# A change to a kernel

A Trainium2 kernel in raw Bass. Each change is traced through the code before it is run; then its result is given, and at the end why.

## The inputs

From the reference program:

~~~python
D_MODEL = 1024
BATCH = 1
SEQ = 256
DEPTH = 1
CHUNK = 64
EPS = 1e-6
GLA_HEADS = 4
GLA_DK = 128
GLA_DV = 128
GLA_LOWRANK = 16
GLA_TAU = 16.0
GLA_QK = GLA_HEADS * GLA_DK
GLA_V = GLA_HEADS * GLA_DV
SGU_GROUPS = 4
SGU_GROUP_DIM = 128
SGU_BLOCK = 128
SGU_W = SGU_GROUPS * SGU_GROUP_DIM
PEER_HEADS = 8
PEER_DKEY = 256
PEER_NKEYS = 128
PEER_TOPK = 16
PEER_EXPERTS = PEER_NKEYS * PEER_NKEYS
PEER_TOKEN_BLOCK = 128
IN_COLS = (GLA_QK, GLA_QK, GLA_V, GLA_V, GLA_LOWRANK, SGU_W, SGU_W, D_MODEL, D_MODEL)
IN_WIDTH = sum(IN_COLS)
ATTN_HEADS = 8
ATTN_QK_DIM = 32
ATTN_V_DIM = 2 * ATTN_QK_DIM
ATTN_WIDTH = ATTN_HEADS * ATTN_V_DIM
Q_BLOCK = 128
SSM_HEADS = 16
SSM_HEAD_DIM = 64
SSM_WIDTH = SSM_HEADS * SSM_HEAD_DIM
SSM_GROUPS = 2
SSM_HEADS_PER_GROUP = SSM_HEADS // SSM_GROUPS
SSM_STATE = 128
CONV_WIDTH = 4
CHUNK_2 = 128
MIX_WIDTH = ATTN_WIDTH + SSM_WIDTH
D_FF = 2816
Q_COLS = ATTN_HEADS * 2 * ATTN_QK_DIM
K_COLS = ATTN_HEADS * 2 * ATTN_QK_DIM
def setup_inputs(seed=0):
    out = dict(first_inputs(seed))
    for name, value in second_inputs(seed + 1).items():
        if name != "x":
            out[name + "_2"] = value
    return out
def setup_inputs(seed=0):
    import zlib
    import numpy as np
    out = dict(_drawn_inputs(seed))
    spreads = {}
    factors = {'gla_norm_g': 7.925,
     'sgu_ln_g': 11.824,
     'sgu_ln_b': 11.82,
     'sgu_b': 8.311,
     'lambda_q1_2': 8.0,
     'lambda_k1_2': 6.248,
     'lambda_k2_2': 45.925,
     'attn_subln_g_2': 3.068,
     'conv_b_2': 3.429,
     'ffn2_post_g_2': 3.571,
     'norm2_g': 2.829}
    for name, (base, spread) in spreads.items():
        noise = np.random.default_rng([zlib.crc32(name.encode()), seed]).standard_normal(out[name].shape)
        drawn = base * np.exp(spread * noise) if base else spread * noise
        out[name] = __import__('jax').numpy.asarray(drawn.astype(out[name].dtype))
    for name, factor in factors.items():
        out[name] = (out[name] * factor).astype(out[name].dtype)
    return out
~~~

## The kernel

This version passes the check below. Parts that the changes do not touch are left out, as marked.

~~~python
import math
from contextlib import ExitStack
import concourse.bass as bass
from concourse import mybir
P = 128
T, D = 256, 1024
NT, NK = T // P, D // P
RING = 3
PART = 1024
ITEM = 2 * PART
NBUF = 3
EPS = 1e-6
GLA_H, GLA_TAU, CH = 4, 16.0, 64
LOWR = 16
# ... lines 15 to 20 stand in the diff
AT_H, AT_D, AT_V = 8, 32, 64
LAMBDA_INIT = 0.8 - 0.6 * math.exp(0.0)
# ... lines 23 to 29 left out
EXP0 = 2 * len(PANELS1)
FFA0 = EXP0 + P
FFI = 3 * NF // 2
MIX0 = FFA0 + FFI
RAW2 = MIX0 + 2 * 8
# ... lines 35 to 41 stand in the diff
S_FFA = S_EXP + 2 * P
S_MIX = S_FFA + 3 * NF
S_XB, S_ZZ = S_MIX + 12, S_MIX + 24
S_WM = S_MIX + 32
S_FFB = S_WM + 8
S_END = S_FFB + 3 * NF
# ... lines 48 to 56 left out
_parts, _counted = 0, 0
# ... lines 58 to 90 left out
def _wide(name, count, order=range(4)):
# ... lines 92 to 106 left out
assert _parts == S_EXP
for _n in range(EARLY):
# ... lines 109 to 115 stand in the diff
_part(other=("a_used", P - 1)), _part(main="ex3")
_use(*[(f"ex{i}", "dve") for i in range(4)])
# ... lines 118 to 138 left out
assert _parts == S_WM
_wide("wm", 8)
assert _parts == S_FFB
FFB_COUNT = _counted
# ... lines 143 to 149 stand in the diff
           ("xs", 4), ("bm", 1), ("pt", 6), ("att", 2), ("ssm", 4), ("ffb", 4)]
T_AT, _n = {}, 0
# ... lines 152 to 154 left out
STREAMS = {"n1": (0, "norm1"), "ya": (0, "gla"), "yb": (4, None), "mg": (0, None), "n2": (0, "norm2"),
# ... lines 156 to 164 left out
def program(nc, x, panels1, experts, ffa, panels2, ffb, cols, conv_cols, w_low, w_gate_up, w_sgu, k12, w_dt,
            row_ln, row_post, row_small, row_lam, out):
    f32 = mybir.dt.float32
    u32 = mybir.dt.uint32
# ... lines 169 to 174 left out
    with ctx:
        def sb(name, shape, dt=f32):
            return ctx.enter_context(nc.sbuf_tensor(name, shape, dt))
        def sem(name):
            return ctx.enter_context(nc.semaphore(name))
        raw = sb("raw", [P, RING, ITEM])
        whi = sb("whi", [P, NBUF, PART], f32r)
        wlo = sb("wlo", [P, NBUF, PART], f32r)
# ... lines 183 to 188 left out
        i1T, i2T, gT = sel[:, 0], sel[:, 1], sel[:, 2]
        ident = sb("ident", [P, P])
        iota = HAl[:, 0, 0:P]
# ... lines 192 to 195 left out
        ps = ctx.enter_context(nc.psum_tensor("ps", [P, 8, 512], f32))
# ... lines 197 to 201 left out
        class Cut:
            def __init__(self, at=0):
                self.at = at
            def __call__(self, *dims):
                n = math.prod(dims)
                v = arena[:, self.at:self.at + n]
                self.at += n
                assert self.at <= P * T - 64, self.at
                if len(dims) == 2:
                    v = v.rearrange("p (a b) -> p a b", a=dims[0])
# ... lines 212 to 218 stand in the diff
        Kk, V, R, SU, SV = (cut(NT, 512) for _ in range(5))
        GA, GB = cut(NT, D), cut(NT, D)
        L, ZA, O, OSQ = (cut(NT, 512) for _ in range(4))
        ST = cut(4, GLA_H, P)
        QT = cut(4, T)
        LNG, LNB = cut(512), cut(512)
# ... lines 225 to 230 stand in the diff
        WL = cut(NK, LOWR)
        DEC = cut(16)
        BNS, MV = cut(NT, 6), cut(NT, 2)
        assert cut.at <= TAIL_AT
        cut = Cut(TAIL_AT)
        XB1 = cut(NK * T // 2).bitcast(bf16).rearrange("p (k t) -> p k t", k=NK)
        WB1 = cut(NBUF * PART // 2).bitcast(bf16).rearrange("p (b n) -> p b n", b=NBUF)
        IOTA = cut(P)
# ... lines 239 to 256 stand in the diff
        XRAW = cut(XC, T + CONVW - 1)
        XBC = cut(XC, T)
        Z = cut(NT, D)
        AQ, AK = cut(4, T), cut(4, T)
        AV = cut(NT, 512)
        XS_AT = cut.at
        XS, XD = cut(NT, D), cut(NT, D)
# ... lines 264 to 281 left out
        cut = Cut(XS_AT)
        XB2 = cut(NK * T // 2).bitcast(bf16).rearrange("p (k t) -> p k t", k=NK)
        WB2 = cut(NBUF * PART // 2).bitcast(bf16).rearrange("p (b n) -> p b n", b=NBUF)
# ... lines 285 to 287 left out
        TA = [TA0, Cut(at_aout)(SSM_H, P)]
# ... lines 289 to 291 left out
        ASQ = prf[:, 3072:4096].rearrange("p (t n) -> p t n", t=NT)
        SSQ = prf[:, 4096:6144].rearrange("p (t n) -> p t n", t=NT)
# ... lines 294 to 305 stand in the diff
        x_in = [sem(f"x_in{tt}") for tt in range(NT)]
        cols_in, low_in, consts_in, rows_in = sem("cols_in"), sem("low_in"), sem("consts_in"), sem("rows_in")
        final_in, post_in, mix_in, out_done = sem("final_in"), sem("post_in"), sem("mix_in"), sem("out_done")
        pool_const, pool_const2 = sem("pool_const"), sem("pool_const2")
        dve_step, act_step, dve_hidden = sem("dve_step"), sem("act_step"), sem("dve_hidden")
        main_done = sem("main_done")
        main_read = {"act": sem("main_read_act"), "dve": sem("main_read_dve")}
        t_done = sem("t_done")
        t_read = [sem("t_read_0"), sem("t_read_1")]
        norm_sq, norm_ms, norm_sd, norm_out = sem("norm_sq"), sem("norm_ms"), sem("norm_sd"), sem("norm_out")
        x_new, x_half = sem("x_new"), sem("x_half")
        gla_abs, gla_ln, gla_l, gla_e = sem("gla_abs"), sem("gla_ln"), sem("gla_l"), sem("gla_e")
        gla_kd, gla_state = sem("gla_kd"), sem("gla_state")
        head_ms, head_sd = sem("head_ms"), sem("head_sd")
        ya_ready, vn_ready, yb_ready, merged, masked = (sem("ya_ready"), sem("vn_ready"), sem("yb_ready"),
# ... lines 321 to 326 stand in the diff
        small_split = sem("small_split")
        gu_done, silu_done, fa_ready, fa_used = sem("gu_done"), sem("silu_done"), sem("fa_ready"), sem("fa_used")
        dt_abs, dt_ln, ad_ready = sem("dt_abs"), sem("dt_ln"), sem("ad_ready")
        conv_out, conv_silu = sem("conv_out"), sem("conv_silu")
        lam_sum, lam_exp = sem("lam_sum"), sem("lam_exp")
        att_max, att_exp, att_a, att_y = sem("att_max"), sem("att_exp"), sem("att_a"), sem("att_y")
        ta_ready, xd_ready, xskip_ready, xds_ready = (sem("ta_ready"), sem("xd_ready"), sem("xskip_ready"),
                                                      sem("xds_ready"))
        w_ready, ssm_gated, ssm_sq, ssm_y = sem("w_ready"), sem("ssm_gated"), sem("ssm_sq"), sem("ssm_y")
# ... lines 336 to 342 left out
        def read_out(eng, name):
            i = MAIN_AT[name]
            who = MAIN[i][1]
            eng.wait_ge(main_read[who], reads_upto(i, who))
# ... lines 347 to 355 left out
        def t_read_wait(eng, i):
            for stage, pairs in TSTAGES:
                j = i - T_AT[stage]
                if 0 <= j < pairs:
                    if stage in STREAMS:
                        eng.wait_ge(xt_lo, STREAM_AT[stage] + j + 1)
                    else:
                        before = sum(1 for s2, n2 in TSTAGES if s2 not in STREAMS for k in range(n2)
                                     if T_AT[s2] + k <= i and (T_AT[s2] + k) % 2 == i % 2)
                        eng.wait_ge(t_read[i % 2], before)
        def t_read_all(eng, stage, pairs):
            last = T_AT[stage] + pairs - 1
            for i in ((last, last - 1) if pairs > 1 else (last,)):
                t_read_wait(eng, i)
        def t_mine(who, stage, pairs):
            return [j for j in range(pairs) if (T_AT[stage] + j) % 2 == who]
# ... lines 372 to 378 stand in the diff
                eng.wait_ge(main_done, MAIN_AT[n] + 1)
            else:
# ... lines 381 to 403 stand in the diff
        def _(sp):
            for tt in range(NT):
                sp.dma_start(X[:, tt, :], x[0, P * tt:P * tt + P, :]).then_inc(x_in[tt], 16)
            sp.dma_start(C[:, :], cols).then_inc(cols_in, 16)
            sp.dma_start(WL, w_low).then_inc(low_in, 16)
            def wait_item_used(item):
                if item in (RAW2, RAW2 + 1):
                    sp.wait_ge(raw_used, item - RAW2 + 1)
                else:
# ... lines 413 to 438 stand in the diff
                load(MIX0 + j, panels2[j])
            stream(FFB0, FFI, ffb, S_FFB)
            for tt, (done, n) in enumerate(((x_half, 4), (x_new, 6))):
                sp.wait_ge(done, n)
                sp.dma_start(out[0, P * tt:P * tt + P, :], X[:, tt, :]).then_inc(out_done, 16)
            sp.wait_ge(out_done, 16 * NT)
        @block.gpsimd
        def _(pool):
            pool.iota(IOTA, pattern=[[1, P]], base=0, channel_multiplier=0,
                      allow_small_or_imprecise_dtypes=True).then_inc(pool_const, 1)
            pool.memset(ident[:, :], 0.0).then_inc(pool_const, 1)
            pool.memset(MDEC, 1.0).then_inc(pool_const, 1)
            pool.memset(C2, 1.0).then_inc(pool_const, 1)
            pool.memset(ALR[0:32, :], 1.0).then_inc(pool_const, 1)
            pool.wait_ge(pool_const, 5)
            pool.affine_select(out=ident[:, :], in_=ident[:, :], compare_op=ALU.not_equal, fill=1.0, base=0,
                               pattern=[[-1, P]], channel_multiplier=1).then_inc(pool_const, 1)
            pool.affine_select(out=MDEC, in_=MDEC, compare_op=ALU.is_gt, fill=0.0, base=0,
                               pattern=[[-1, P]], channel_multiplier=1).then_inc(pool_const, 1)
            pool.wait_ge(pool_const, 7)
            pool.affine_select(out=MDEC[:, 0:CH], in_=MDEC[:, 0:CH], compare_op=ALU.is_ge, fill=0.0, base=CH - 1,
                               pattern=[[0, CH]], channel_multiplier=-1).then_inc(pool_const, 1)
            pool.affine_select(out=C2[:, 0:1], in_=C2[:, 0:1], compare_op=ALU.is_ge, fill=0.0, base=CH - 1,
                               pattern=[[0, 1]], channel_multiplier=-1).then_inc(pool_const, 1)
            pool.affine_select(out=C2[:, 1:2], in_=C2[:, 1:2], compare_op=ALU.is_ge, fill=0.0, base=-CH,
                               pattern=[[0, 1]], channel_multiplier=1).then_inc(pool_const, 1)
            pool.wait_ge(rows_in, 16 * 3)
# ... lines 466 to 473 stand in the diff
            pool.memset(MGT, 1.0).then_inc(pool_const2, 1)
            pool.memset(XRAW[:, :, 0:CONVW - 1], 0.0).then_inc(pool_const2, 1)
            pool.iota(DB[:, 0:P], pattern=[[1, P]], base=0, channel_multiplier=-1,
                      allow_small_or_imprecise_dtypes=True).then_inc(pool_const2, 1)
            pool.iota(DB[:, P:384], pattern=[[1, T]], base=-P, channel_multiplier=-1,
# ... lines 479 to 488 left out
            pool.wait_ge(part_lo, S_ZZ)
# ... lines 490 to 515 left out
        def _(pe):
# ... lines 517 to 536 left out
            def chunk_in(k):
# ... lines 538 to 542 left out
                        pe.wait_ge(xt_b, B_STREAMS[stage] + (k - STREAMS[stage][0]) // 2 + 1)
# ... lines 544 to 550 stand in the diff
                    last = products(out, (wh[:, k], wl[:, k]), (XTh[:, k], XTl[:, k], x3[:, k]), False,
# ... lines 552 to 559 stand in the diff
                        pe.matmul(out[:, T:], wl[:, k], XTh[:, k], start=False, stop=False)
                    last = pe.matmul(out, wh[:, k], XT[:, k], start=k == 0, stop=k == NK - 1)
                    if k < NK - 1:
                        pe.matmul(out[:, T:], wl[:, k], XTh[:, k], start=False, stop=False)
                return last
            def v_part(outs, p, acts, start, stop, order=range(4)):
                last = []
                for i in order:
# ... lines 568 to 574 stand in the diff
            def wide_panel(names, p, chunks, start=True, order=range(4)):
                for n, k in enumerate(chunks):
                    stop = n == len(chunks) - 1
                    pe.wait_ge(part_lo, p + n + 1)
# ... lines 579 to 586 left out
            def by_token(names, p):
                for name in names:
                    claim(pe, name)
                for j in range(4):
                    pe.wait_ge(part_lo, p + j + 1)
                    for tt in range(NT):
                        t = slice(P * tt, P * tt + P)
                        for q in range(2):
                            k, c = 2 * j + q, slice(512 * q, 512 * q + 512)
# ... lines 596 to 602 stand in the diff
                    if j < 3:
                        last.then_inc(part_used, 1)
            def by_feature(names, p):
                for c in range(2 * len(names)):
                    if c % 2 == 0:
                        claim(pe, names[c // 2])
                    pe.wait_ge(part_lo, p + c + 1)
                    u_part(bank(names[c // 2])[:, T * (c % 2):T * (c % 2) + T], p + c)\
                        .then_inc(main_done if c % 2 else part_used, 1)
            def raw_panel(names, items, acts):
# ... lines 613 to 620 stand in the diff
                                last = pe.matmul(bank(names[2 * tt + hf]), acts[2 * j + k][:, P * tt:P * tt + P],
# ... lines 622 to 625 left out
            pe.wait_ge(pool_const, 6)
            transposes("n1", tiles(XN, NK), norm=0)
# ... lines 628 to 689 left out
            transposes("ya", tiles(O, 4))
# ... lines 691 to 698 left out
            transposes("yb", tiles(SU, 4))
# ... lines 700 to 702 left out
            transposes("mg", tiles(XN, NK), by_half=merged)
# ... lines 704 to 706 left out
            transposes("n2", tiles(XN, NK), norm=1)
# ... lines 708 to 721 left out
            def hidden(p, b):
                u_part(ps[:, 4 + b, 0:T], p).then_inc(h_done, 1)
            def hidden_wide(p, b):
                u_wide(ps[:, 4 + b], p).then_inc(h_done, 1)
            for n in range(UN):
                pe.wait_ge(part_lo, S_EXP + n + 1)
# ... lines 728 to 760 stand in the diff
                pe.wait_ge(h_sum, n + (1 - EARLY))
                hidden_wide(u, b)
                output(n, u + 1, n * 2 + (S_EXP + 4), b)
            def output(n, p, lo, b, start=False, stop=False):
                pe.wait_ge(part_lo, lo)
# ... lines 766 to 921 left out
        def _(act):
            steps = [0]
            parts = [0]
            def split_to(p):
                for q in range(parts[0], p + 1):
                    round_part(act, q)
                parts[0] = max(parts[0], p + 1)
# ... lines 929 to 1021 left out
            for h in range(PEER_H + 1):
# ... lines 1023 to 1026 left out
                if h:
                    b = take(f"sc{h - 1}")
                    read_done(act.activation(SC[:, 2 * h - 2:2 * h].rearrange("p a t k -> p (a t k)"), b, ACT.Copy))
            def early_gelu(n, b):
                act.wait_ge(h_done, n + 1)
                act.activation(G[:, n, :], ps[:, 4 + b, 0:T], ACT.Gelu_apprx_tanh).then_inc(gelu_done, 1)
# ... lines 1033 to 1050 stand in the diff
            act.activation(gT, t_bank("idx", 1)[:, 0:T], ACT.Copy).then_inc(t_read[1], 1)
            t_read_wait(act, T_AT["idx"] + 1)
# ... lines 1053 to 1075 stand in the diff
            split_to(S_PRE + UN - 1)
# ... lines 1077 to 1085 stand in the diff
                expert_gelu(n, n % 2)
# ... lines 1087 to 1097 stand in the diff
            expert_gelu(P - 2, 0)
            split_to(S_EXP + 2 * P - 1)
            expert_gelu(P - 1, 1)
            split_to(S_FFA + 1)
# ... lines 1102 to 1104 left out
            act.dma_start(PG, row_post[1:2, :].broadcast_to([P, D])).then_inc(post_in, 16)
# ... lines 1106 to 1112 left out
            def feed_forward(s0, base):
# ... lines 1114 to 1122 left out
                with act.Fori(1, NF // 2 - 1, 1) as i:
                    for s in range(2):
# ... lines 1125 to 1138 stand in the diff
                split_to(s0 + 3 * NF - 2)
                silu(NF - 2, 0)
# ... lines 1141 to 1150 left out
            act.dma_start(PG, row_post[2:3, :].broadcast_to([P, D])).then_inc(post_in, 16)
# ... lines 1152 to 1224 left out
            act.dma_start(PG, row_post[3:4, :].broadcast_to([P, D])).then_inc(post_in, 16)
# ... lines 1226 to 1230 left out
        def _(dve):
            steps = [0]
# ... lines 1233 to 1239 stand in the diff
                for end in (S_PRE, S_WM, S_END):
                    if p < end:
# ... lines 1242 to 1258 left out
            def norm_mean(i, parts):
                dve.wait_ge(norm_sq, sum(NORM_PARTS[:i + 1]))
                src = nst[:, i % 2, 0:2]
                if parts == 4:
                    s = nst[:, i % 2, 0:4].rearrange("p (t h) -> p t h", t=2)
                    src = nst[:, i % 2, 4:6]
# ... lines 1265 to 1300 left out
            def turned(stage, pairs, dst, gain=None):
                for j in t_mine(0, stage, pairs):
                    turned_pair(stage, j)
                    for q in range(2):
                        k = 2 * j + q
                        src = t_bank(stage, j)[:, T * q:T * q + T]
# ... lines 1307 to 1481 left out
            for side, (rank, dst) in enumerate(((IA, I1S), (IB, I2S))):
                rank = rank.rearrange("p t (h k) -> p (t h) k", h=PEER_H)
                idf = IDF.rearrange("p t (h s) k -> p (t h) s k", s=2)[:, :, side, :]
                for j in range(TOPK):
                    ins = dve.scalar_tensor_tensor(PICK[:, j, :].rearrange("p (n k) -> p n k", k=TOPK), rank, float(j),
                                                   idf[:, :, j:j + 1].broadcast_to(ranks3), ALU.is_equal, ALU.mult)
                link(ins)
# ... lines 1489 to 1505 stand in the diff
            t_read_wait(dve, T_AT["idx"] + 1)
            def gate_times(g, b):
                dve.wait_ge(gate_out, g + 1)
# ... lines 1509 to 1539 stand in the diff
                dve.tensor_copy(HAh[:, b, :], G[:, n, :]).then_inc(dve_hidden, 1)
                dve.wait_ge(dve_hidden, n + 1)
                dve.tensor_tensor(HAl[:, b, :], G[:, n, :], HAh[:, b, :].bitcast(f32), ALU.subtract).then_inc(a_ready, 1)
            for n in range(UN):
                early_hidden(n, n % 2, wait_used=(n >= 2))
                split_to(S_PRE + n + 1)
            with dve.Fori(1, EARLY // UN, 1) as i:
                for s in range(UN):
# ... lines 1548 to 1554 stand in the diff
                dve.wait_ge(h_done, n + 1)
                dve.tensor_reduce(HID[:, b, :], ps[:, 4 + b].rearrange("p (a t) -> p t a", a=2), AX, ALU.add)\
                   .then_inc(h_sum, 1)
            def expert_gate(n, b):
                dve.wait_ge(gelu_done, n + 1)
                dve.wait_ge(a_ready, n)
                dve.tensor_tensor(HAf, HID[:, b, :], G[:, n, :], ALU.mult).then_inc(dve_hidden, 1)
# ... lines 1562 to 1565 left out
                dve.tensor_tensor(HAl[:, b, :], HAf, HAh[:, b, :].bitcast(f32), ALU.subtract).then_inc(a_ready, 1)
            hidden_sum(EARLY, 0)
            for n in range(EARLY, EARLY + UN):
                split_to(S_EXP + 2 + 2 * n)
                hidden_sum(n + 1, (n + 1) % 2)
                expert_gate(n, n % 2)
                split_to(S_EXP + 3 + 2 * n)
            with dve.Fori(1, (P - 2 - EARLY) // UN, 1) as i:
                for s in range(UN):
# ... lines 1575 to 1582 stand in the diff
            parts[0] = S_EXP + 2 * P - 2
            split_to(S_EXP + 2 * P - 2)
            hidden_sum(P - 1, 1)
            expert_gate(P - 2, 0)
            split_to(S_EXP + 2 * P - 1)
# ... lines 1588 to 1604 left out
            def feed_forward(s0, base):
# ... lines 1606 to 1633 left out
                with dve.Fori(1, NF // 2 - 1, 1) as i:
                    for s in range(2):
                        f, p = i * 2 + s, s0 + 2 + 3 * s
# ... lines 1637 to 1644 stand in the diff
                parts[0] = s0 + 3 * NF - 4
# ... lines 1646 to 1804 left out
def kernel(**inputs):
# ... lines 1806 to 1829 left out
    experts = items(np.concatenate([u[:EARLY], v[:EARLY], u[EARLY:EARLY + 2], between, v[-2:]]))
# ... lines 1831 to 1868 left out
~~~

## The check

Each version is built for the chip and then run in the instruction-level simulator with its race detector on. The run must end, and the outputs must be finite and agree with the reference within bounds. A version can fail by a data race, a semaphore race, a deadlock, NaN or inf, wrong values, a read of memory that it has not written, or a refusal by the build. The simulator fills memory that was never written with NaN and refuses most reads of bytes that still belong to an earlier tile.

## Change 1, to the kernel above

~~~diff
--- before.py
+++ after.py
@@ -15,6 +15,7 @@
 PEER_H, TOPK, NKEYS = 8, 16, 128
 ONES = 8
 BY_ACT = 6
+FOUR = 4
 NEG = -3.0e38
 FF = 2816
 NF = FF // P
@@ -35,7 +36,9 @@
 FFB0 = RAW2 + 2 * 3
 ITEMS = FFB0 + FFI
 S_WA, S_WB, S_WO, S_WQ, S_EXP = (4 * n for n in (10, 11, 12, 14, 18))
-EARLY = 24
+FIRST, BESIDE = 28, 32
+EARLY = FIRST + BESIDE
+S_G = S_EXP + FIRST
 S_PRE = S_EXP + EARLY
 S_LATE = S_EXP + 2 * EARLY
 UN = 2 * NBUF
@@ -109,7 +112,7 @@
     _part(other=("h_done", _n + 1))
 for _n in range(EARLY):
     _part(other=("a_used", _n + 1))
-assert _parts == S_LATE and EARLY % UN == 0 and (P - 2 - EARLY) % UN == 0
+assert _parts == S_LATE and BESIDE % FOUR == 0 and EARLY % UN == 0 and (P - 2 - EARLY) % UN == 0
 _part(other=("h_done", EARLY + 1)), _part(other=("h_done", EARLY + 2))
 for _n in range(EARLY, P - 2):
     _part(other=("h_done", _n + 3)), _part(other=("a_used", _n + 1))
@@ -143,7 +146,19 @@
 _feed_forward(NF, "fb")
 assert _parts == S_END
 MAIN_AT = {name: i for i, (name, _) in enumerate(MAIN)}
-T_PART = {"n1": -1, "ya": S_WA - 1, "yb": S_WA + 3, "mg": S_WO - 1, "n2": S_WQ - 1, "idx": S_PRE - 1,
+I_G, I_PRE = EXP0 + FIRST // 2, EXP0 + EARLY // 2
+def ring_of(n, turn, two, three):
+    if n < two:
+        return n % turn
+    if n < three:
+        return (two + (n - two) % 2) % turn
+    return (two + (n - three)) % turn
+PART_BUF = [ring_of(p, NBUF, S_G, S_PRE) for p in range(S_END)]
+ITEM_SLOT = [ring_of(i, RING, I_G, I_PRE) for i in range(ITEMS)]
+SPARE_BUF, SPARE_SLOT = (S_G + 2) % NBUF, (I_G + 2) % RING
+def before_in(ring, n):
+    return next((m for m in range(n - 1, -1, -1) if ring[m] == ring[n]), None)
+T_PART = {"n1": -1, "ya": S_WA - 1, "yb": S_WA + 3, "mg": S_WO - 1, "n2": S_WQ - 1, "idx": S_G - 2,
           "ffa": S_FFA - 1, "mix": S_MIX - 1, "xs": S_WM - 1, "bm": S_WM - 1, "pt": S_WM - 1, "att": S_WM - 1,
           "ssm": S_WM, "ffb": S_FFB - 1}
 TSTAGES = [("n1", 4), ("ya", 2), ("yb", 2), ("mg", 4), ("n2", 4), ("idx", 2), ("ffa", 4), ("mix", 4),
@@ -212,7 +227,8 @@
                 if len(dims) == 3:
                     v = v.rearrange("p (a b c) -> p a b c", a=dims[0], b=dims[1])
                 return v
-        QP_AT = 24000
+        QP_AT = 2 * D
+        CONST_AT = 28096
         TAIL_AT = 29440
         cut = Cut()
         XN = cut(NT, D)
@@ -225,6 +241,7 @@
         WS = cut(4, P)
         cut = Cut(QP_AT)
         QP = cut(16, T)
+        cut = Cut(CONST_AT)
         MDEC, WG, ALR = cut(P), cut(512), cut(T)
         C2 = cut(2)
         KS = cut(2, P)
@@ -239,18 +256,20 @@
         cut = Cut(EARLY * T)
         SC = cut(16, NT, P)
         CAND = cut(NT, PEER_H, 256)
+        VAL = cut(NT, 16, TOPK)
+        BEST = cut(NT, P)
+        IDX = cut(NT, 16, TOPK).bitcast(u32)
+        CI = cut(NT, P).bitcast(u32)
+        PST = cut(NT, PEER_H)
+        assert cut.at <= CONST_AT
+        cut = Cut(EARLY * T)
         PICK = cut(TOPK * NT * P // 2).bitcast(bf16).rearrange("p (j n) -> p j n", j=TOPK)
-        VAL = cut(NT, 16, TOPK)
         IDF = cut(NT, 16, TOPK)
-        BEST = cut(NT, P)
         GS = cut(NT, P)
         IA, IB = cut(NT, P), cut(NT, P)
         I1S, I2S = cut(NT, P), cut(NT, P)
-        IDX = cut(NT, 16, TOPK).bitcast(u32)
-        CI = cut(NT, P).bitcast(u32)
         CIA = cut(NT, P).bitcast(u32)
-        PST = cut(NT, PEER_H)
-        assert cut.at <= QP_AT
+        assert cut.at <= EARLY * T + 16 * NT * P
         G = arena[:, :].rearrange("p (c t) -> p c t", c=P)
         cut = Cut()
         XN2 = cut(NT, D)
@@ -294,12 +313,8 @@
         MIXA = AQ
         HID, HAf = sel[:, 0:2], sel[:, 2]
         FG = XBC.rearrange("p c t -> p (c t)")[:, 0:D]
-        ones_item = EXP0 + EARLY // 2 + 2
-        ones_slot = ones_item % RING
-        b1 = (S_PRE + 1) % NBUF
-        ONE1 = whi[:, b1:b1 + 2].rearrange("p b (j c) -> p b j c", j=ONES)
-        HOT2 = wlo[:, b1:b1 + 2].rearrange("p b (j c) -> p b j c", j=ONES)
-        ONE2 = raw[:, ones_slot].rearrange("p (b j c) -> p b j c", b=2, j=ONES)
+        ONE1 = [t[:, SPARE_BUF].rearrange("p (j c) -> p j c", j=ONES) for t in (whi, wlo)]
+        ONE2 = raw[:, SPARE_SLOT].rearrange("p (b j c) -> p b j c", b=2, j=ONES)
         slot_ready = [sem(f"slot_ready{s}") for s in range(RING)]
         part_hi, part_lo, part_used = sem("part_hi"), sem("part_lo"), sem("part_used")
         raw_used, xt_hi, xt_lo, xt_b = sem("raw_used"), sem("xt_hi"), sem("xt_lo"), sem("xt_b")
@@ -321,6 +336,7 @@
                                                         sem("merged"), sem("masked"))
         top_shift, top_exp, sel_ready = sem("top_shift"), sem("top_exp"), sem("sel_ready")
         hot_ready, one_ready, one_scaled = sem("hot_ready"), sem("one_ready"), sem("one_scaled")
+        beside_ones, beside_done = sem("beside_ones"), sem("beside_done")
         gate_mm, gate_out, gate_mul = sem("gate_mm"), sem("gate_out"), sem("gate_mul")
         h_sum, gate_sum = sem("h_sum"), sem("gate_sum")
         h_done, gelu_done, a_ready, a_used = sem("h_done"), sem("gelu_done"), sem("a_ready"), sem("a_used")
@@ -372,7 +388,12 @@
         def item_of(p):
             return p // 2 if p < S_WM else p // 2 + 2
         def half(item, h):
-            return raw[:, item % RING, PART * h:PART * h + PART]
+            return raw[:, ITEM_SLOT[item], PART * h:PART * h + PART]
+        def buf(p):
+            return PART_BUF[p]
+        def wait_loaded(eng, item, more=0):
+            nth = ITEM_SLOT[:item + 1].count(ITEM_SLOT[item])
+            eng.wait_ge(slot_ready[ITEM_SLOT[item]], more + 16 * nth)
         def wait_part_used(eng, p):
             kind, n = PART_END[p]
             if kind == "main":
@@ -381,23 +402,23 @@
                 eng.wait_ge({"part_used": part_used, "h_done": h_done, "a_used": a_used, "gu_done": gu_done,
                              "fa_used": fa_used}[kind], n)
         def round_part(act, p):
-            act.wait_ge(slot_ready[item_of(p) % RING], 16 * (item_of(p) // RING + 1))
+            wait_loaded(act, item_of(p))
             if p >= NBUF:
-                wait_part_used(act, p - NBUF)
-            act.activation(whi[:, p % NBUF, :], half(item_of(p), p % 2), ACT.Copy).then_inc(part_hi, 1)
+                wait_part_used(act, before_in(PART_BUF, p))
+            act.activation(whi[:, buf(p), :], half(item_of(p), p % 2), ACT.Copy).then_inc(part_hi, 1)
         def pooled(p):
-            return S_WQ <= p < S_PRE or S_ZZ <= p < S_WM
+            return S_WQ <= p < S_G or S_ZZ <= p < S_WM
         def low_weights(p):
             if pooled(p):
-                return (WB1 if p < S_FFA else WB2)[:, p % NBUF, :]
-            return wlo[:, p % NBUF, :]
+                return (WB1 if p < S_FFA else WB2)[:, buf(p), :]
+            return wlo[:, buf(p), :]
         def third_acts(p):
             if pooled(p):
                 return XB1 if p < S_FFA else XB2
             return XTh
         def rest_part(eng, p):
             eng.wait_ge(part_hi, p + 1)
-            eng.tensor_tensor(low_weights(p), half(item_of(p), p % 2), whi[:, p % NBUF, :].bitcast(f32),
+            eng.tensor_tensor(low_weights(p), half(item_of(p), p % 2), whi[:, buf(p), :].bitcast(f32),
                               ALU.subtract).then_inc(part_lo, 1)
         block = ctx.enter_context(nc.Block())
         @block.sync
@@ -413,26 +434,35 @@
                     p = 2 * (item if item < RAW2 else item - 2) + 1
                     sp.wait_ge(part_lo, p + 1)
             def load(item, src):
-                if item >= RING:
-                    wait_item_used(item - RING)
-                sp.dma_start(raw[:, item % RING, :], src).then_inc(slot_ready[item % RING], 16)
+                before = before_in(ITEM_SLOT, item)
+                if before is not None:
+                    wait_item_used(before)
+                sp.dma_start(raw[:, ITEM_SLOT[item], :], src).then_inc(slot_ready[ITEM_SLOT[item]], 16)
             for j in range(EXP0):
                 load(j, panels1[j])
             def stream(item0, count, src, split0):
                 for j in range(RING):
-                    if item0 + j == ones_item:
+                    if item0 == I_PRE and ITEM_SLOT[item0 + j] == SPARE_SLOT:
                         sp.wait_ge(gate_mm, T // ONES)
                     load(item0 + j, src[j])
                 turns = (count - RING) // RING
                 with sp.Fori(0, turns, 1) as i:
                     for s in range(RING):
                         sp.wait_ge(part_lo, i * (2 * RING) + (split0 + 2 * s + 2))
-                        sp.dma_start(raw[:, (item0 + s) % RING, :], src[i * RING + (RING + s)])\
-                          .then_inc(slot_ready[(item0 + s) % RING], 16)
+                        slot = ITEM_SLOT[item0 + s]
+                        sp.dma_start(raw[:, slot, :], src[i * RING + (RING + s)]).then_inc(slot_ready[slot], 16)
                 for j in range(RING * (turns + 1), count):
                     load(item0 + j, src[j])
-            stream(EXP0, EARLY // 2, experts, S_EXP)
-            stream(EXP0 + EARLY // 2, P - EARLY // 2, experts[EARLY // 2:], S_PRE)
+            stream(EXP0, FIRST // 2, experts, S_EXP)
+            beside = experts[FIRST // 2:]
+            for j in range(2):
+                load(I_G + j, beside[j])
+            with sp.Fori(0, BESIDE // 4 - 1, 1) as i:
+                for s in range(2):
+                    slot = ITEM_SLOT[I_G + s]
+                    sp.wait_ge(part_lo, i * 4 + (S_G + 2 * s + 2))
+                    sp.dma_start(raw[:, slot, :], beside[i * 2 + (2 + s)]).then_inc(slot_ready[slot], 16)
+            stream(I_PRE, P - EARLY // 2, experts[EARLY // 2:], S_PRE)
             sp.dma_start(FG, row_post[0:1, :].broadcast_to([P, D])).then_inc(final_in, 16)
             stream(FFA0, FFI, ffa, S_FFA)
             for j in range(FFB0 - MIX0):
@@ -466,8 +496,10 @@
             for g in range(4):
                 pool.affine_select(out=WS[:, g, 0:CH], in_=WS[:, g, 0:CH], compare_op=ALU.is_ge, fill=0.0,
                                    base=CH - 1, pattern=[[0, CH]], channel_multiplier=-1).then_inc(masked, 1)
+            pool.wait_ge(merged, 4)
+            pool.memset(G[:, FIRST:EARLY, :], 1.0).then_inc(beside_ones, 1)
             pool.wait_ge(part_lo, S_WQ)
-            for p in range(S_WQ, S_PRE):
+            for p in range(S_WQ, S_G):
                 rest_part(pool, p)
             pool.wait_ge(x_new, 2)
             pool.memset(MLE, 1.0).then_inc(pool_const2, 1)
@@ -544,7 +576,7 @@
                 if stage and k + 1 == STREAMS[stage][0] + 2 * dict(TSTAGES)[stage]:
                     chunks_of[0] = None
             def u_part(out, p):
-                wh = whi[:, p % NBUF].rearrange("p (k e) -> p k e", k=NK)
+                wh = whi[:, buf(p)].rearrange("p (k e) -> p k e", k=NK)
                 wl, x3 = low_weights(p).rearrange("p (k e) -> p k e", k=NK), third_acts(p)
                 for k in range(NK):
                     chunk_in(k)
@@ -552,8 +584,8 @@
                                     k == 0, k == NK - 1)
                 return last
             def u_wide(out, p):
-                wh = whi[:, p % NBUF].rearrange("p (k e) -> p k e", k=NK)
-                wl = wlo[:, p % NBUF].rearrange("p (k e) -> p k e", k=NK)
+                wh = whi[:, buf(p)].rearrange("p (k e) -> p k e", k=NK)
+                wl = wlo[:, buf(p)].rearrange("p (k e) -> p k e", k=NK)
                 for k in range(NK):
                     chunk_in(k)
                     if k == NK - 1:
@@ -568,7 +600,7 @@
                     tt, hf = i // 2, i % 2
                     t, c = slice(P * tt, P * tt + P), slice(512 * hf, 512 * hf + 512)
                     last.append(products(outs[i], tuple(a[:, t] for a in acts),
-                                         (whi[:, p % NBUF, c], wlo[:, p % NBUF, c]), True, start, stop))
+                                         (whi[:, buf(p), c], wlo[:, buf(p), c]), True, start, stop))
                 return last
             def hidden_acts(b):
                 return HAh[:, b], HAl[:, b], HAh[:, b]
@@ -596,7 +628,7 @@
                             chunk_in(k)
                             last = products(bank(names[tt]),
                                             (XTh[:, k, t], XTl[:, k, t], third_acts(p + j)[:, k, t]),
-                                            (whi[:, (p + j) % NBUF, c], low_weights(p + j)[:, c]), True,
+                                            (whi[:, buf(p + j), c], low_weights(p + j)[:, c]), True,
                                             k == 0, k == NK - 1)
                         if j == 3:
                             last.then_inc(main_done, 1)
@@ -613,8 +645,8 @@
                 for name in names:
                     claim(pe, name)
                 for j, item in enumerate(items):
-                    pe.wait_ge(slot_ready[item % RING], 16 * (item // RING + 1))
-                    w = raw[:, item % RING, :].rearrange("p (c n) -> p c n", n=512)
+                    wait_loaded(pe, item)
+                    w = raw[:, ITEM_SLOT[item], :].rearrange("p (c n) -> p c n", n=512)
                     for tt in range(NT):
                         for hf in range(2):
                             for k in range(2):
@@ -728,33 +760,47 @@
                 if n >= 2:
                     pe.wait_ge(gelu_done, n - 1)
                 hidden(S_EXP + n, n % 2)
-            with pe.Fori(1, EARLY // UN, 1) as i:
+            with pe.Fori(1, FIRST // UN, 1) as i:
                 for s in range(UN):
                     pe.wait_ge(part_lo, i * UN + (S_EXP + s + 1))
                     pe.wait_ge(gelu_done, i * UN + (s - 1))
                     hidden(S_EXP + s, s % 2)
+            for n in range(FIRST // UN * UN, FIRST):
+                pe.wait_ge(part_lo, S_EXP + n + 1)
+                pe.wait_ge(gelu_done, n - 1)
+                hidden(S_EXP + n, n % 2)
             pe.wait_ge(sel_ready, 1)
             transposes("idx", [s[:, tt, :] for s in (I1S, I2S, GS) for tt in range(NT)])
             def gate_products(b):
                 for j in range(ONES):
                     last = pe.matmul(ps[:, 4 + 2 * b + j // 4, P * (j % 4):P * (j % 4) + P],
-                                     ONE1[:, b, j, :].bitcast(f32), ONE2[:, b, j, :], start=True, stop=True)
+                                     ONE1[b][:, j, :].bitcast(f32), ONE2[:, b, j, :], start=True, stop=True)
                 last.then_inc(gate_mm, 1)
-            pe.wait_ge(gelu_done, EARLY)
-            for g in range(2):
+            def beside(g, s):
+                pe.wait_ge(part_lo, g + (S_G + 1))
+                pe.wait_ge(beside_done, g - 1)
+                u_part(ps[:, s % 2, 0:T], S_G + s).then_inc(h_done, 1)
                 pe.wait_ge(one_ready, g + 1)
                 pe.wait_ge(one_scaled, g + 1)
-                gate_products(g)
-            with pe.Fori(1, T // (2 * ONES), 1) as pair:
-                g = pair * 2
-                for b in range(2):
-                    pe.wait_ge(one_ready, g + (b + 1))
-                    pe.wait_ge(one_scaled, g + (b + 1))
-                    pe.wait_ge(gate_out, g + (b - 1))
-                    pe.wait_ge(gate_mul, g + (b - 1))
-                    gate_products(b)
+                pe.wait_ge(gate_out, g - 1)
+                pe.wait_ge(gate_mul, g - 1)
+                gate_products(s % 2)
+            pe.wait_ge(gelu_done, FIRST)
+            for g in range(FOUR):
+                if g < 2:
+                    pe.wait_ge(part_lo, S_G + g + 1)
+                    u_part(ps[:, g, 0:T], S_G + g).then_inc(h_done, 1)
+                    pe.wait_ge(one_ready, g + 1)
+                    pe.wait_ge(one_scaled, g + 1)
+                    gate_products(g)
+                else:
+                    beside(g, g)
+            with pe.Fori(1, BESIDE // FOUR, 1) as i:
+                for s in range(FOUR):
+                    beside(i * FOUR + s, s)
             pe.wait_ge(gate_out, T // ONES)
             pe.wait_ge(gate_mul, T // ONES)
+            pe.wait_ge(beside_done, BESIDE)
             exps = [bank(f"ex{i}") for i in range(4)]
             def expert(n, u, b):
                 pe.wait_ge(part_lo, n * 2 + (S_EXP + 3))
@@ -1033,18 +1079,18 @@
             for n in range(UN):
                 split_to(S_EXP + n + 2)
                 early_gelu(n, n % 2)
-            with act.Fori(1, EARLY // UN - 1, 1) as i:
+            with act.Fori(1, FIRST // UN - 1, 1) as i:
                 for s in range(UN):
                     n, p = i * UN + s, S_EXP + s + 2
-                    act.wait_ge(slot_ready[item_of(p) % RING], i * 16 + 16 * (item_of(p) // RING + 1))
+                    wait_loaded(act, item_of(p), i * 16)
                     act.wait_ge(h_done, n)
-                    act.activation(whi[:, p % NBUF, :], half(item_of(p), p % 2), ACT.Copy).then_inc(part_hi, 1)
+                    act.activation(whi[:, buf(p), :], half(item_of(p), p % 2), ACT.Copy).then_inc(part_hi, 1)
                     early_gelu(n, s % 2)
-            parts[0] = S_PRE - UN + 2
-            for n in range(EARLY - UN, EARLY):
-                split_to(min(S_EXP + n + 2, S_PRE - 1))
+            turned_to = (FIRST // UN - 1) * UN
+            parts[0] = S_EXP + turned_to + 2
+            for n in range(turned_to, FIRST):
+                split_to(S_EXP + n + 2)
                 early_gelu(n, n % 2)
-            split_to(S_PRE)
             act.wait_ge(top_shift, 1)
             act.activation(GS, GS, ACT.Exp).then_inc(top_exp, 1)
             turned_pair("idx", 1)
@@ -1053,23 +1099,35 @@
             def gate_scale(g, b):
                 act.wait_ge(hot_ready, g + 1)
                 for j in range(BY_ACT):
-                    last = act.activation(ONE2[:, b, j, :], HOT2[:, b, j, :].bitcast(f32), ACT.Copy,
+                    last = act.activation(ONE2[:, b, j, :], ONE2[:, b, j, :], ACT.Copy,
                                           scale=gT[:, bass.ds(g * ONES + j, 1)])
                 last.then_inc(one_scaled, 1)
             def gate_copy(g, b):
                 act.wait_ge(gate_mm, g + 1)
                 src = ps[:, 4 + 2 * b:6 + 2 * b, :].rearrange("p k (j c) -> p c (k j)", j=4)
                 act.activation(G[:, EARLY:, bass.ds(g * ONES, ONES)], src[:, EARLY:], ACT.Copy).then_inc(gate_out, 1)
-            act.wait_ge(part_lo, S_PRE)
+            def beside_gelu(g, b):
+                act.wait_ge(h_done, g + (FIRST + 1))
+                act.activation(ps[:, b, 0:T], ps[:, b, 0:T], ACT.Gelu_apprx_tanh).then_inc(gelu_done, 1)
             gate_scale(0, 0)
-            gate_scale(1, 1)
-            gate_copy(0, 0)
-            with act.Fori(1, T // (2 * ONES), 1) as pair:
-                g = pair * 2
-                for b in range(2):
-                    gate_scale(g + b, b)
-                    gate_copy(g + (b - 1), 1 - b)
-            gate_copy(T // ONES - 1, 1)
+            split_to(S_G + 1)
+            for g in range(1, FOUR):
+                beside_gelu(g - 1, (g - 1) % 2)
+                split_to(S_G + g + 1)
+                gate_copy(g - 1, (g - 1) % 2)
+                gate_scale(g, g % 2)
+            with act.Fori(1, BESIDE // FOUR, 1) as i:
+                for s in range(FOUR):
+                    g, p = i * FOUR + s, S_G + s + 1
+                    beside_gelu(g - 1, (s - 1) % 2)
+                    wait_loaded(act, item_of(p), i * 16)
+                    act.wait_ge(h_done, g + FIRST)
+                    act.activation(whi[:, buf(p), :], half(item_of(p), p % 2), ACT.Copy).then_inc(part_hi, 1)
+                    gate_copy(g - 1, (s - 1) % 2)
+                    gate_scale(g, s % 2)
+            parts[0] = S_PRE + 1
+            beside_gelu(BESIDE - 1, 1)
+            gate_copy(BESIDE - 1, 1)
             def expert_gelu(n, b):
                 act.wait_ge(h_sum, n + (1 - EARLY))
                 act.activation(HID[:, b, :], HID[:, b, :], ACT.Gelu_apprx_tanh).then_inc(gelu_done, 1)
@@ -1077,9 +1135,9 @@
             with act.Fori(1, EARLY // UN, 1) as i:
                 for s in range(UN):
                     n, p = i * UN + s, S_PRE + s
-                    act.wait_ge(slot_ready[item_of(p) % RING], i * 16 + 16 * (item_of(p) // RING + 1))
+                    wait_loaded(act, item_of(p), i * 16)
                     act.wait_ge(a_used, n - 2)
-                    act.activation(whi[:, p % NBUF, :], half(item_of(p), p % 2), ACT.Copy).then_inc(part_hi, 1)
+                    act.activation(whi[:, buf(p), :], half(item_of(p), p % 2), ACT.Copy).then_inc(part_hi, 1)
             parts[0] = S_LATE
             for n in range(EARLY, EARLY + UN):
                 split_to(S_EXP + 3 + 2 * n)
@@ -1087,11 +1145,11 @@
             with act.Fori(1, (P - 2 - EARLY) // UN, 1) as i:
                 for s in range(UN):
                     n, p = i * UN + (EARLY + s), S_LATE + 2 + 2 * s
-                    act.wait_ge(slot_ready[item_of(p) % RING], i * (2 * 16) + 16 * (item_of(p) // RING + 1))
+                    wait_loaded(act, item_of(p), i * (2 * 16))
                     act.wait_ge(a_used, n - 1)
-                    act.activation(whi[:, p % NBUF, :], half(item_of(p), 0), ACT.Copy).then_inc(part_hi, 1)
+                    act.activation(whi[:, buf(p), :], half(item_of(p), 0), ACT.Copy).then_inc(part_hi, 1)
                     act.wait_ge(h_done, n + 2)
-                    act.activation(whi[:, (p + 1) % NBUF, :], half(item_of(p), 1), ACT.Copy).then_inc(part_hi, 1)
+                    act.activation(whi[:, buf(p + 1), :], half(item_of(p), 1), ACT.Copy).then_inc(part_hi, 1)
                     expert_gelu(n, s % 2)
             parts[0] = S_EXP + 2 * P - 2
             split_to(S_EXP + 2 * P - 2)
@@ -1125,14 +1183,14 @@
                         f, p = i * 2 + s, s0 + 2 + 3 * s
                         for j in range(3):
                             q = p + j
-                            act.wait_ge(slot_ready[item_of(q) % RING], i * 16 + 16 * (item_of(q) // RING + 1))
+                            wait_loaded(act, item_of(q), i * 16)
                             if j == 0:
                                 act.wait_ge(part_used, f + (counted + 1))
                             elif j == 1:
                                 act.wait_ge(gu_done, f + (base + 1))
                             else:
                                 act.wait_ge(fa_used, f + used)
-                            act.activation(whi[:, q % NBUF, :], half(item_of(q), q % 2), ACT.Copy)\
+                            act.activation(whi[:, buf(q), :], half(item_of(q), q % 2), ACT.Copy)\
                                .then_inc(part_hi, 1)
                         silu(f, s)
                 parts[0] = s0 + 3 * NF - 4
@@ -1233,7 +1291,7 @@
             parts = [0]
             def split_to(p):
                 for q in range(parts[0], p + 1):
-                    if not (S_WQ <= q < S_PRE or S_ZZ <= q < S_WM):
+                    if not pooled(q):
                         rest_part(dve, q)
                 parts[0] = max(parts[0], p + 1)
             def limit(p):
@@ -1489,17 +1547,17 @@
                 for n in (8, 4, 2):
                     link(dve.tensor_tensor(PICK[:, 0:n, :], PICK[:, 0:n, :], PICK[:, n:2 * n, :], ALU.add))
                 link(dve.tensor_tensor(dst.rearrange("p t k -> p (t k)"), PICK[:, 0, :], PICK[:, 1, :], ALU.add))
+            dve.wait_ge(pool_const, 1)
+            dve.tensor_copy(iota, IOTA)
+            dve.wait_ge(part_lo, S_G)
+            split_to(S_G)
             dve.wait_ge(top_exp, 1)
             pst = PST.rearrange("p t h -> p (t h)")
             link(dve.tensor_reduce(pst, gs, AX, ALU.add))
             link(dve.reciprocal(pst, pst))
             dve.tensor_tensor(gs, gs, pst.unsqueeze(2).broadcast_to([P, NT * PEER_H, TOPK]), ALU.mult)\
                .then_inc(sel_ready, 1)
-            dve.wait_ge(gelu_done, EARLY)
-            split_to(S_PRE)
             turned_pair("idx", 0)
-            dve.wait_ge(pool_const, 1)
-            dve.tensor_copy(iota, IOTA)
             dve.tensor_copy(i1T, t_bank("idx", 0)[:, 0:T])
             link(dve.tensor_copy(i2T, t_bank("idx", 0)[:, T:2 * T]))
             dve.sem_inc(t_read[0], 1)
@@ -1509,31 +1567,51 @@
                 src = ps[:, 4 + 2 * b:6 + 2 * b, :].rearrange("p k (j c) -> p c (k j)", j=4)[:, 0:EARLY]
                 early = G[:, 0:EARLY, bass.ds(g * ONES, ONES)]
                 dve.tensor_tensor(early, early, src, ALU.mult).then_inc(gate_mul, 1)
+            def beside_times(g, b, m):
+                dve.wait_ge(gelu_done, g + (FIRST + 1))
+                dve.wait_ge(gate_mul, g + 1)
+                slot = G[:, FIRST + m, :] if isinstance(m, int) else G[:, bass.ds(m + FIRST, 1), :].squeeze(1)
+                dve.tensor_tensor(slot, slot, ps[:, b, 0:T], ALU.mult).then_inc(beside_done, 1)
+            def hots(out, idx, g, n):
+                shape = [P, n, P]
+                return dve.tensor_tensor(out, iota.bitcast(f32).unsqueeze(1).broadcast_to(shape),
+                                         idx[:, bass.ds(g * ONES, n)].unsqueeze(2).broadcast_to(shape),
+                                         ALU.is_equal)
             def one_hots(g, b, first=False):
-                def hots(out, idx, n):
-                    shape = [P, n, P]
-                    return dve.tensor_tensor(out, iota.bitcast(f32).unsqueeze(1).broadcast_to(shape),
-                                             idx[:, bass.ds(g * ONES, n)].unsqueeze(2).broadcast_to(shape),
-                                             ALU.is_equal)
-                hots(HOT2[:, b, 0:BY_ACT, :], i2T, BY_ACT).then_inc(hot_ready, 1)
-                hots(ONE1[:, b], i1T, ONES)
+                hots(ONE2[:, b, 0:BY_ACT, :], i2T, g, BY_ACT).then_inc(hot_ready, 1)
+                hots(ONE1[b], i1T, g, ONES)
                 if not first:
-                    gate_times(g + (-2), b)
+                    dve.wait_ge(beside_done, g - 1)
+                    gate_times(g - 1, 1 - b)
                 for j in range(BY_ACT, ONES):
                     t1 = bass.ds(g * ONES + j, 1)
                     ins = dve.tensor_scalar(ONE2[:, b, j, :], iota.bitcast(f32), i2T[:, t1], gT[:, t1], ALU.is_equal,
                                             ALU.mult)
                 ins.then_inc(one_ready, 1)
-            for g in range(2):
-                one_hots(g, g, first=True)
-            with dve.Fori(1, T // (2 * ONES), 1) as pair:
-                g = pair * 2
-                for b in range(2):
-                    dve.wait_ge(gate_mm, g + (b - 1))
-                    one_hots(g + b, b)
-            for b in range(2):
-                gate_times(T // ONES - 2 + b, b)
+            dve.wait_ge(beside_ones, 1)
+            for g in range(FOUR):
+                split_to(S_G + g)
+                if g >= 2:
+                    dve.wait_ge(gate_mm, g - 1)
+                one_hots(g, g % 2, first=g == 0)
+                if g:
+                    beside_times(g - 1, (g - 1) % 2, g - 1)
+            with dve.Fori(1, BESIDE // FOUR, 1) as i:
+                for s in range(FOUR):
+                    g, p = i * FOUR + s, S_G + s
+                    dve.wait_ge(part_hi, g + (S_G + 1))
+                    dve.tensor_tensor(wlo[:, buf(p), :], half(item_of(p), p % 2), whi[:, buf(p), :].bitcast(f32),
+                                      ALU.subtract).then_inc(part_lo, 1)
+                    dve.wait_ge(gate_mm, g - 1)
+                    one_hots(g, s % 2)
+                    beside_times(g - 1, (s - 1) % 2, g - 1)
+            parts[0] = S_PRE
+            split_to(S_PRE)
+            dve.wait_ge(beside_done, BESIDE - 1)
+            gate_times(BESIDE - 1, 1)
+            beside_times(BESIDE - 1, 1, BESIDE - 1)
             dve.wait_ge(gate_mul, T // ONES)
+            dve.wait_ge(beside_done, BESIDE)
             def early_hidden(n, b, wait_used=True):
                 if wait_used:
                     dve.wait_ge(a_used, n - 1)
@@ -1548,7 +1626,7 @@
                     n, p = i * UN + s, S_PRE + s + 1
                     early_hidden(n, s % 2)
                     dve.wait_ge(part_hi, n + (S_PRE + 2))
-                    dve.tensor_tensor(wlo[:, p % NBUF, :], half(item_of(p), p % 2), whi[:, p % NBUF, :].bitcast(f32),
+                    dve.tensor_tensor(wlo[:, buf(p), :], half(item_of(p), p % 2), whi[:, buf(p), :].bitcast(f32),
                                       ALU.subtract).then_inc(part_lo, 1)
             parts[0] = S_LATE + 1
             def hidden_sum(n, b):
@@ -1575,8 +1653,8 @@
                     n, p = i * UN + (EARLY + s), S_LATE + 2 + 2 * s
                     for j in range(2):
                         dve.wait_ge(part_hi, n * 2 + (S_EXP + 3 + j))
-                        dve.tensor_tensor(wlo[:, (p + j) % NBUF, :], half(item_of(p), j),
-                                          whi[:, (p + j) % NBUF, :].bitcast(f32), ALU.subtract).then_inc(part_lo, 1)
+                        dve.tensor_tensor(wlo[:, buf(p + j), :], half(item_of(p), j),
+                                          whi[:, buf(p + j), :].bitcast(f32), ALU.subtract).then_inc(part_lo, 1)
                         if j == 0:
                             hidden_sum(n + 1, (s + 1) % 2)
                             expert_gate(n, s % 2)
@@ -1637,8 +1715,8 @@
                         for j in range(3):
                             q = p + j
                             dve.wait_ge(part_hi, f * 3 + (s0 + 3 + j))
-                            dve.tensor_tensor(wlo[:, q % NBUF, :], half(item_of(q), q % 2),
-                                              whi[:, q % NBUF, :].bitcast(f32), ALU.subtract).then_inc(part_lo, 1)
+                            dve.tensor_tensor(wlo[:, buf(q), :], half(item_of(q), q % 2),
+                                              whi[:, buf(q), :].bitcast(f32), ALU.subtract).then_inc(part_lo, 1)
                             if j == 0:
                                 gate_add(f, s)
                         times_up(f, s)
~~~

### Trace

1. Hunks in order.
 - Constants: FOUR=4, FIRST=28, BESIDE=32, EARLY 24→60, S_G=S_EXP+28. S_EXP=72, so S_G=100, S_PRE=132, S_LATE=192.
 - The assert gains BESIDE%4. PART_BUF and ITEM_SLOT replace p%NBUF and item%RING, leaving a spare buffer and a spare slot. T_PART idx becomes S_G-2.
 - Arena: QP moves to 2048, a new CONST_AT=28096, and SC/CAND/VAL.../PICK re-cut from EARLY*T=15360.
 - ONE1 sits in whi/wlo[SPARE_BUF], ONE2 in raw[SPARE_SLOT]; HOT2 is removed.
 - New semaphores: beside_ones, beside_done.
 - SP: three streams. Pool: memset of G[:,28:60], rest parts only to S_G.
 - PE: FIRST loop, then beside interleaved with gate products in banks 0 and 1. ACT: beside_gelu in place in PSUM. DVE: beside_times, one_hots; rest parts from S_G.

2. Constants. UN=6: EARLY%UN=0; (128-2-60)=66, 66%6=0; 32%4=0. FIRST//UN=4, so the PE loop covers n=6..23 and the tail 24..27. ACT: the first UN by split, the loop i=1..2 covers n=6..17, turned_to=18, tail 18..27. The last split_to is S_EXP+29=S_G+1=101, so ACT has rounded parts 72..101. The loop rounds part n+2; after n=17 that is part 91, so the next is 92, and parts[0]=72+18+2=92 agrees.

3. Ring maps. PART_BUF: p<100 gives p%3, so 99→0, 98→2, 97→1. From 100 to 131 the value is (100+(p-100)%2)%3: 100→1, 101→2, 102→1, and so on. From 132 it is (100+p-132)%3: 132→1, 133→2, 134→0. SPARE_BUF=102%3=0. The last user of buffer 0 before the gate stage is part 99.
 I_G: EXP0=2*len(PANELS1); 72 parts at two per item make EXP0=36, so I_G=50, I_PRE=66. Slots: 50→2, 51→0, spare=52%3=1. Item 49→1 is the last user of slot 1 and holds parts 98, 99. From 66: 2, 0, 1.

4. Do loops whose period is UN=6 stay consistent after the shift? Parts from 132 have period 3, items period 3 from 66. ACT's n=6.. with i*16 more: 6 parts = 3 items = one load per slot, correct. The beside loop: 4 parts = 2 items, 16 per slot per turn, with period 2, correct. FFA/FFB loops: 3 parts per step, six per trip, same; RAW2 items lie in ITEM_SLOT too. split_to(S_EXP+…) forms are list-based.
 wait_loaded counts loads in the same slot, so nth is exact. stream(EXP0,14): turns=(14-3)//3=3, i=0..2 loads 3..11, then 12, 13 via load; those wait on before_in items. In-loop wait: i*6+72+2s+2 is the part_lo of item j=i*3+s, right.

5. SP beside loop: load(50) waits before_in slot 2, i.e. item 47; load(51) waits 48. Loop i=0..6: item 52+2i+s waits part_lo ≥ 4i+100+2s+2, both parts of item 50+2i+s. 2+7*2=16 items. Good. stream(66,98): j=0 slot 2 waits item 64; j=1 slot 0 waits item 65; j=2 slot 1 equals the spare and waits gate_mm 32 first, then before_in (49). turns=95//3=31, tail 96..97. Does gate_mm=32 close the last DVE and ACT writes into ONE2? The PE's last products wait on one_ready and one_scaled, so yes.

6. Is part_lo single-valued in order? Pool does parts 56..99, DVE from 100. DVE's line `dve.wait_ge(part_lo, S_G)` stands before split_to(100), so Pool's increments up to 100 precede DVE's. Pooled parts' low halves live in WB1, so wlo buffers 0..2 were last used by a part before S_WQ. split_to skips parts already pooled and then does 100: rest_part waits part_hi 101. ACT rounds 100 in the tail, n=26 (72+28=100), before top_exp; 101 comes at n=27. So no cycle: DVE waits on ACT's part 100, which needs slot 2's item 50 and part 97 used (h_done 26).

7. ONE1[0]=whi[0], ONE1[1]=wlo[0]. DVE writes whi[0] in one_hots(0). Last reader of whi[0] is PE part 99 and Pool's rest of 99. Order: turned_pair("idx",0) waits PE's idx transposes, which PE issues after part 99's matmul; transposes finish later in order. DVE also waited part_lo 100. ONE2 slot 1 had item 49, read by ACT (part_hi) and Pool, both covered by part_lo 100. Part 134→buffer 0 rewritten by ACT waits before_in: part 99 only, h_done. ACT's own program reaches it after gate_copy(31), which waits gate_mm 32, so PE reads of ONE1 are complete. wlo[0] is DVE-written after waiting gate_mul 32. Closed.

8. Arena space. SC 16*2*128=4096, CAND 2*8*256=4096, VAL 512, BEST 256, IDX 512, CI 256, PST 16: 9744+15360=25104≤28096. Second cut: PICK 16*256/2=2048, wait-free sum IDF 512, GS 256, IA/IB 512, I1S/I2S 512, CIA 256: 4096, exactly SC's size. These overlay SC, not CAND. Is SC dead when PICK and CIA are written? CIA and IDF come from CI and IDX after selection; the top-k over SC produces VAL and IDX and then CAND is built from VAL, so SC should be dead; the middle lines are left out.
 QP is 2048..6144, overlapping whatever G columns 8..23 hold; early gelu writes G[0:28], up to 7168. QP's readers are the score matmuls before. S_WQ panels read XTh; XN occupies 0..2048 and the query banks evacuate to QP. XN is followed by Kk, V, R..., dead at that time by the `ya`/`yb` stages. early_gelu's write over QP needs PE score matmuls done: PE issues them before part S_EXP hidden products, and ACT's SC copies follow them in its program. Good.

9. Pool memset of G[:,28:60] covers 7168..15360 while waiting only `merged` ≥4. Tenants there: with Kk at 2048, Kk,V,R,SU,SV take 1024 each to 7168; GA 7168..9216, GB ..11264; L,ZA,O,OSQ ..15360. ST starts at 15360. So the memset lands exactly on GA, GB, L, ZA, O, OSQ. The merged increments are those that make XN for "mg" (`by_half=merged`), whose inputs are GA, GB and the branch outputs. merged of 4 means all halves formed. O was transposed by PE in "ya", before the merge. Are GA/GB dead after the merge? The residual uses X, which is separate. The norm2 square scratch could use OSQ, an unseen line; its definition as scratch for head norms sits in `cut`, and the printed lines show no later reader.

10. PSUM banks for beside: ps[:,0/1,0:T] with gate banks 4+2b..5+2b. Hidden early uses banks 4, 5. Gate products at g=0 write banks 4, 5 after `pe.wait_ge(gelu_done, FIRST)`. The "idx" transposes use t banks, left out; T banks read by ACT (gT) and DVE (i1T) come before their scale and hots, which one_ready needs, but PE part g=0 writes bank 0 beforehand. Are t banks 2 and 3 or 0 and 1? "idx" T pairs against exps ex0..3 and banks 4..5 for hidden point to t banks 6, 7; then gate b=1 writes 6, 7 after one_ready, which follows all t reads on DVE, and one_scaled on ACT. Banks 0 and 1 held query products and scores; ACT has copied every wq and sc bank before h_done turns matter (gelu_done 28). Closed by that wait.

11. Steady trip g=4, s=0. PE: part_lo 105, beside_done 3 (slot 2's read of bank 0 finished), matmul, one_ready 5, one_scaled 5, gate_out 3, gate_mul 3, gate_products(0).
 ACT before: beside_gelu(3) waits h_done 32; rounding part 105 (buffer 2) waits h_done 32, part 103's use, good; gate_copy(3) waits gate_mm 4; gate_scale(4) waits hot_ready 5.
 DVE: part_hi 105 (ACT rounded in g=3: split_to 104), rest; gate_mm 3; hots(4); beside_done 3; gate_times(3) needs gate_mm 4; then one_ready 5; beside_times(3) needs gelu_done 32. PE's gate_mm 4 needs one_ready 4, given in trip 3. gate_mul 3 arrived in DVE trip 3 (gate_times 2). No cycle.

12. ACT gate_scale in place over ONE2[b,0:6] reads after hot_ready; ACT's write at g follows gate_mm g-1 through DVE's hots. ACT gate_copy and DVE gate_times both read bank pair 4+2b after gate_mm g+1: two engines on one PSUM bank. Does anything order them? The old version had the same pair of readers; the Trainium skill's PSUM page says reads against reads collide on chip. The checker accepts the printed version's pair, whose timing concurrency was the same: DVE gate_times(g-2) formerly ran against ACT gate_copy(g-1), different banks. The simulator's detector is ordering-based, and gate_times waits gate_out g+1 in both versions, so it closes on that equality of hazard.
 In the beside bank: ACT reads and writes ps[b], DVE reads after gelu_done g+29. ordered.

13. beside_times slot: G[:,28+m] starts as ones, multiplied by gelu; gate_times multiplies G[:,0:60] for 8 tokens each g. Product commutes. The read-after-write on DVE: gate_times(g-1) after beside_done g-1; beside_times(g-1) touches columns gate_times(g-1) just wrote. It waits gelu_done g+28. Does anything order gate_times(g-1) before beside_times(g-1)? Between them on DVE stand two tensor_scalars with one_ready. The Vector page states that DRAIN does not make same-engine read-after-write safe, yet that one intervening op removes it. Here two intervene; with no wait or explicit drain between them, a race detector requiring a semaphore would flag it. However, the old code's repeated gate_times over disjoint columns never showed this form. Indirect: gelu_done g+28 comes from ACT after h_done, not from gate_mul. PE gate_mul waits reach only g-1. The author placed a `beside_done` wait for the reverse direction. Existing code in DVE uses link() and dve_hidden waits for same-engine dependences, such as `dve.wait_ge(dve_hidden, n + 1)`, which shows ordering is tracked on this engine.

14. Last trip and exit: gate_times(31), then beside_times(31) back to back; this is a direct neighbour. It reads G[:,59,0:256], including columns 248..255 just written by gate_times(31). gelu_done 60 is satisfiable earlier. Here no compute instruction stands between, and a stale read of those columns would lose the gate factor.

15. Weighing. Rings, loads, semaphore counts and the arena close. The leading doubt is the DVE read-after-write between gate_times and beside_times on G, on every trip and barest at g=31. The forecast is a data race, with the unseen PSUM and arena lines as the remaining doubt.

Verdict before the run: it fails with a data race (chance of passing: 27 in 100).

### Result

The version passed the check. It also gave the right result on a Trainium2 chip.

## Why change 1 passed

A near version failed with a semaphore race:

~~~text
SemaphoreRace: DVE (I-7577) increments semaphore 104:part_lo from 100 to 101 and is not ordered after PE (I-2442)'s wait for it >= 99, which can be met by Pool (I-526) (incremented it to 99) and also by this update: on hardware the wait may pass after either.
~~~

From that version to this one:

~~~diff
--- before.py
+++ after.py
@@ -1121,5 +1121,5 @@
                     g, p = i * FOUR + s, S_G + s + 1
                     beside_gelu(g - 1, (s - 1) % 2)
-                    wait_loaded(act, item_of(p), i * 32)
+                    wait_loaded(act, item_of(p), i * 16)
                     act.wait_ge(h_done, g + FIRST)
                     act.activation(whi[:, buf(p), :], half(item_of(p), p % 2), ACT.Copy).then_inc(part_hi, 1)
@@ -1550,4 +1550,5 @@
             dve.wait_ge(pool_const, 1)
             dve.tensor_copy(iota, IOTA)
+            dve.wait_ge(part_lo, S_G)
             split_to(S_G)
             dve.wait_ge(top_exp, 1)
~~~

The fragile place is the hand-over of `part_lo` from Pool to DVE. `S_EXP` is 72 and `S_G` is 100; Pool's `range(S_WQ, S_G)` and DVE's later rests increment one counter.

PE's hidden product 26 waits for 99. DVE's increment for part 100 waits for `part_hi` 101. ACT's rounding of part 100 in buffer 1 waits for item 50's load and for the use of part 97 (`h_done` 26), and neither says anything of PE's wait for 99 or of Pool's increment to 99. In the near version DVE could therefore, as far as any wait orders it, take part in meeting that wait. This matches the message: Pool to 99, DVE from 100 to 101.

`dve.wait_ge(part_lo, S_G)` before `split_to(S_G)` puts all of Pool's increments up to 100 first, so DVE's update can no longer be what meets that wait. The rule, that no wait may be met by differing unordered increments, comes from the message.

The other hunk is a separate matter. With `i * 32`, trip 1 would wait at part 105 (item 52) for item 54's load, which SP issues only after `part_lo` 106. That is likely a deadlock; the near version had this line too, but the message it ended with reports only the race on `part_lo`. One trip loads 16 per slot, so `i * 16` agrees.

The trace in hindsight. Steps 13 to 15 overlooked `dve.wait_ge(gate_mul, g + 1)` in `beside_times`, which waits for `gate_times`; the race forecast did not come. "A race detector requiring a semaphore would flag it" does not apply, since that wait stands between the two. The pair `gate_times(BESIDE - 1, 1)` then `beside_times(BESIDE - 1, 1, BESIDE - 1)` is in the passing version and was not flagged. In the loop two `tensor_scalar` writes intervene, which the Trainium skill's VectorE page says removes staleness. In the loop and at the end alike, the wait on `gate_mul` orders the read of the slot, columns 248 to 255 of slot 59 included, after `gate_times`.

Step 12 closed on "equality of hazard" and called the timing the same, though by its own words DVE formerly lagged by `g + (-2)`, on other banks; now both engines read the banks of `g - 1`. The printed wait `dve.wait_ge(gate_out, g + 1)` in `gate_times` separates the two reads, since ACT's `gate_copy` increments `gate_out`. The skill's PSUM page calls overlapping reads of one bank by two engines a collision; with that wait the two reads do not overlap.

Step 6 had already closed the real risk, quoting the deciding wait.

To carry over. When successive parts of one counted stream move from one engine to another, check that the new engine's first increment is ordered after the old engine's last one, or after every wait that the old engine's increments meet. Count each loop's loads per slot for its wait step.
